# A change to a kernel

A Trainium2 kernel in Tile. Each change is traced through the code before it is run; then its result is given, and at the end why.

## The inputs

From the reference program:

~~~python
D_MODEL = 1024
BATCH = 1
SEQ = 256
DEPTH = 1
GRID_W = 64
CTX_LEN = 256
ATT_HEADS = 8
ATT_KV_HEADS = 2
ATT_GROUP = ATT_HEADS // ATT_KV_HEADS
ATT_HEAD_DIM = 64
ATT_WIDTH = ATT_HEADS * ATT_HEAD_DIM
ATT_KV_WIDTH = ATT_KV_HEADS * ATT_HEAD_DIM
WINDOW = 128
BLOCK = 128
ROPE_BASE = 10000.0
HG_WIDTH = D_MODEL // 2
HG_EXPAND = 128
HG_HEADS = HG_WIDTH // HG_EXPAND
CHUNK = 64
D_FF = 2816
N_MOD = 9
IN_WIDTH = ATT_WIDTH + 2 * ATT_KV_WIDTH + 5 * HG_WIDTH + 2 * D_MODEL
EPS = 1e-6
NEG_INF = -1e30
DEPTH_2 = 2
Q_BLOCK = 128
NEG_INF_2 = -1e30
LN_EPS = 1e-5
RMS_EPS = 1e-6
MLA_HEADS = 4
MLA_Q_RANK = 256
MLA_KV_RANK = 128
MLA_NOPE = 64
MLA_ROPE = 32
MLA_V = 64
ROPE_THETA = 10000.0
SB_HEADS = 4
SB_DIM = 64
SW_Q_HEADS = 8
SW_KV_HEADS = 2
SW_DIM = 64
SW_WINDOW = 128
DF_HEADS = 4
DF_DIM = 32
DF_VDIM = 2 * DF_DIM
A_WIDTH = MLA_HEADS * MLA_V
B_WIDTH = SB_HEADS * SB_DIM
C_WIDTH = SW_Q_HEADS * SW_DIM
D_WIDTH = DF_HEADS * DF_VDIM
N_BRANCH = 4
N_EXPERTS = 32
TOP_K = 2
def setup_inputs(seed=0):
    out = dict(first_inputs(seed))
    for name, value in second_inputs(seed + 1).items():
        if name != "x":
            out[name + "_2"] = value
    return out
def setup_inputs(seed=0):
    import zlib
    import numpy as np
    out = dict(_drawn_inputs(seed))
    spreads = {}
    factors = {'norm_pre': 3.391,
     'norm_post': 3.667,
     'attn_sink': 8.0,
     'hgrn_lb_fwd': 4.74,
     'hgrn_lb_bwd': 3.657,
     'hgrn_norm': 4.477,
     'mla_q_norm_2': 8.0,
     'mla_kv_norm_2': 8.0,
     'sw_sinks_2': 7.076,
     'df_lq1_2': 5.989,
     'df_lk1_2': 4.456,
     'df_lq2_2': 8.0,
     'df_lk2_2': 8.0,
     'df_subln_2': 8.0,
     'b_gate_2': 8.0,
     'ln1_b_2': 2.895,
     'ln2_b_2': 3.519}
    for name, (base, spread) in spreads.items():
        noise = np.random.default_rng([zlib.crc32(name.encode()), seed]).standard_normal(out[name].shape)
        drawn = base * np.exp(spread * noise) if base else spread * noise
        out[name] = __import__('jax').numpy.asarray(drawn.astype(out[name].dtype))
    for name, factor in factors.items():
        out[name] = (out[name] * factor).astype(out[name].dtype)
    return out
~~~

## The kernel

This version passes the check below. Parts that the changes do not touch are left out, as marked.

~~~python
import math
from collections import deque
from contextlib import ExitStack
import numpy as np
import concourse.bass as bass
import concourse.tile as tile
from concourse import mybir
FT = mybir.dt.float32
FR = mybir.dt.float32r
I32 = mybir.dt.int32
AF = mybir.ActivationFunctionType
OP = mybir.AluOpType
AX = mybir.AxisListType
PSUM = bass.MemoryType.PSUM
D = 1024
DT = 8
S = 256
FF = 2816
FT_N = 22
CAP = 32
ETB = 2
QUADS = 8
RING3 = 10
RING4 = 3
SHARED = 13
class Weights:
    def __init__(self, nc):
        self.nc = nc
        self.seq = []
        self.free = {"raw": deque(), "split": deque()}
        self.loaded = self.ready = self.taken = 0
        self.raw, self.parts, self.held, self.out = {}, {}, {}, []
        self.names = 0
        self.end = {}
    def add(self, ap, split=True, end=None):
        self.add_units([ap[i] for i in range(ap.shape[0])], split, end)
    def add_units(self, aps, split=True, end=None):
        self.seq += [(a, split) for a in aps]
        if end:
            self.end[end] = len(self.seq)
    def slots(self, kind, pool, n, until=None, **tag):
        for _ in range(n):
            self.free[kind].append((pool, f"{kind}{self.names}", self.end[until] if until else 1 << 30, tag))
            self.names += 1
# ... lines 45 to 52 left out
        kind, slot = self.held.pop(i)
# ... lines 54 to 65 left out
    def _prepare(self):
        nc = self.nc
        self._load()
        while self.ready < self.loaded:
            i = self.ready
            if self.seq[i][1]:
# ... lines 72 to 75 left out
                lo = slot[0].tile([128, 1024], FR, name=slot[1] + "l", **slot[3])
# ... lines 77 to 91 left out
    def more(self, out=None):
# ... lines 93 to 97 left out
def build(tc, A, out):
    nc = tc.nc
    es = ExitStack()
    V, SC, PE, GP = nc.vector, nc.scalar, nc.tensor, nc.gpsimd
    E = es.enter_context
    const = E(tc.tile_pool(name="const", bufs=1))
    psum = E(tc.tile_pool(name="psum", bufs=4, space=PSUM))
    st = Weights(nc)
    def pmm(tag="mm"):
        return psum.tile([128, 512], FT, name=tag, tag=tag, bufs=4)
# ... lines 108 to 111 left out
    def add(o, a, b):
        tt(o, a, b, OP.add)
    def copy_act(o, a):
        SC.activation(o, a, AF.Copy)
    def split(hi, lo, x):
        SC.activation(hi, x, AF.Copy)
        V.tensor_tensor(out=lo, in0=x, in1=hi, op=OP.subtract)
    def mm3(o, lh, ll, rh, rl, first, last):
        PE.matmul(o, lhsT=lh, rhs=rh, start=first, stop=False)
        PE.matmul(o, lhsT=lh, rhs=rl, start=False, stop=False)
        PE.matmul(o, lhsT=ll, rhs=rh, start=False, stop=last)
    def rsqrt(pool, v, n):
        t = pool.tile([128, n], I32, name="rs_t", bufs=2)
        y = pool.tile([128, n], FT, name="rs_y", bufs=4)
        w = pool.tile([128, n], FT, name="rs_w", bufs=2)
        V.tensor_scalar(t, v.bitcast(I32), 1, None, op0=OP.logical_shift_right)
        V.tensor_scalar(y.bitcast(I32), t, -1.0, float(0x5F3759DF), op0=OP.mult, op1=OP.add)
        for _ in range(3):
            V.scalar_tensor_tensor(w, y, -0.5, v, op0=OP.mult, op1=OP.mult)
            V.tensor_tensor(out=w, in0=w, in1=y, op=OP.mult)
            V.scalar_tensor_tensor(y, w, 1.5, y, op0=OP.add, op1=OP.mult)
        return y
# ... lines 134 to 136 left out
        V.tensor_scalar(t, v.bitcast(I32), 1, None, op0=OP.logical_shift_right)
# ... lines 138 to 145 left out
    GP.dma_start(out=cols, in_=A["cols"])
    ident = const.tile([128, 128], FT, name="ident")
    GP.dma_start(out=ident, in_=A["ident"])
    X = const.tile([128, 2, D], FT, name="X")
# ... lines 150 to 158 left out
    own = Weights(nc)
# ... lines 160 to 183 left out
    for d in range(DT):
# ... lines 185 to 188 left out
    st.add(A["w_out"], end="mixer")
    st.add(A["f2_in"])
    st.add(A["f2_out"], end="ffn2")
    for l in range(2):
        for n in ("ta", "fm_sw", "tb", "fm_df", "fm_sb", "fm_kr", "mla"):
            if n == "ta":
                st.add(A[n][l][0:2], "pool")
                st.add(A[n][l][2:])
            else:
                st.add(A[n][l])
# ... lines 199 to 208 stand in the diff
    st.slots("split", spl.enter_context(tc.tile_pool(name="splitp", bufs=1)), 2, "merge0")
    b1 = ExitStack()
    p1 = b1.enter_context(tc.tile_pool(name="p1", bufs=1))
    sel = p1.tile([128, 2], FT, name="sel")
    GP.dma_start(out=sel, in_=A["sel"])
    for i in range(2):
        SC.dma_start(out=X[:, i, :], in_=A["x"][i * 128:(i + 1) * 128, :])
    pc = ExitStack()
    pC = pc.enter_context(tc.tile_pool(name="pC", bufs=1, side="right"))
    C = pC.tile([128, 2, D], FT, name="C")
    for i in range(2):
        SC.dma_start(out=C[:, i, :], in_=A["ctx"][i * 128:(i + 1) * 128, :])
    tok = [X[:, 0, :], X[:, 1, :], C[:, 0, :], C[:, 1, :]]
    f = ExitStack()
    pf = f.enter_context(tc.tile_pool(name="pf", bufs=1))
    st.slots("raw", pf, 4, "first", tag="hid2", bufs=12)
    st.slots("split", pf, 4, "first", tag="hid2", bufs=12)
# ... lines 226 to 233 left out
    def ada_step(n, half, tag="ax"):
        if half == 0:
            ada_P[n] = pmm(tag)
        P = ada_P[n]
# ... lines 238 to 252 left out
        V.tensor_tensor(out=mod[:, 4 * n:4 * n + 4, :], in0=P2[:, 0:8].rearrange("p (a b) -> p a b", b=2),
                        in1=cols[:, OB + 4 * n:OB + 4 * n + 4, None].to_broadcast([128, 4, 2]), op=OP.add)
# ... lines 255 to 265 left out
    def bcast_rows(dst, c, scale=1.0):
# ... lines 267 to 272 left out
    def gate_rows(pool, i, r, w):
# ... lines 274 to 276 left out
        G = pool.tile([128, D], FT, name="G", bufs=1)
        bcast_rows(G, c, ROOT)
        return G
    def diagonal(pool, c):
        d = pool.tile([128, 128], FT, name="diag", bufs=3)
        SC.activation(d, ident, AF.Copy, scale=c)
        return d
# ... lines 284 to 290 left out
    def tile_T(x, emit, scale=None):
        for h in range(2):
            P = pmm("ax")
            P4 = P.rearrange("p (a b) -> p a b", a=4)
            for b in range(4):
                PE.matmul(P4[:, b, :], lhsT=x[:, 512 * h + 128 * b:512 * h + 128 * b + 128],
                          rhs=ident if scale is None else scale, start=True, stop=True)
            emit(4 * h, P4)
    def affine(o, p, g, b, act):
        if act:
            SC.activation(o, p, AF.Identity, bias=b, scale=g)
        else:
            V.tensor_scalar(o, p, g, b, op0=OP.mult, op1=OP.add)
    def affine_T(pool, x, i, dst, g, b, scale):
        sl = slice(128 * i, 128 * i + 128)
        def emit(d0, P):
            h = pool.tile([128, 4, 128], FT, name="h32t", bufs=2)
            for c in range(4):
                affine(h[:, c, :], P[:, c, :], g(d0 + c), b(d0 + c), d0 == 0)
            hi, lo = (dst[k][:, d0:d0 + 4, sl] for k in ("hi", "lo"))
# ... lines 311 to 316 left out
    def normed(pool, x, bufs=2):
        ss = pool.tile([128, 1], FT, name="ss", bufs=4)
        y = pool.tile([128, D], FT, name="xn", bufs=bufs)
        SC.activation(y, x, AF.Square, accum_out=ss)
        V.tensor_scalar(ss, ss, D * 1e-6, None, op0=OP.add)
        r = rsqrt1(pool, ss)
        V.tensor_scalar(y, x, r, None, op0=OP.mult)
# ... lines 324 to 335 left out
                GP.tensor_scalar(dst["hi"][:, d, :], h, 1.0, None, op0=OP.mult)
            else:
                V.tensor_copy(dst["hi"][:, d, :], h)
            V.tensor_tensor(out=dst["lo"][:, d, :], in0=h, in1=dst["hi"][:, d, :], op=OP.subtract)
        transposed_rows(ys, emit)
    class Post:
        def __init__(self, pool, x, G, y=None):
            self.pool, self.x, self.G = pool, x, G
            self.y = pool.tile([128, D], FT, name="py", bufs=2) if y is None else y
            self.sum_to = y is not None
            self.ss = pool.tile([128, 2], FT, name="pss", bufs=4)
        def half(self, h, P):
            sl = slice(512 * h, 512 * h + 512)
            y = self.y[:, sl]
            if self.sum_to:
                V.tensor_tensor(out=y, in0=P, in1=y, op=OP.add)
                P = y
            scr = self.pool.tile([128, 512], FT, name="pscr", bufs=1)
            SC.activation(scr, P, AF.Square, accum_out=self.ss[:, h:h + 1])
            (GP if self.sum_to else V).tensor_tensor(out=y, in0=P, in1=self.G[:, sl], op=OP.mult)
# ... lines 356 to 363 left out
    xT = [pf.tile([128, 2, 512], FT, name="xT", tag="Y", bufs=4) for _ in range(DT // 2)]
    ys = [normed(pf, t, 4) for t in tok]
    def rows_of(r):
        def keep(d, P):
            (copy_act if d % 2 else V.tensor_copy)(xT[d // 2][:, d % 2, 256 * r:256 * r + 256], P[:, :256])
# ... lines 369 to 381 left out
                GP.tensor_scalar(hT["hi"][:, d, :], xd, 1.0, None, op0=OP.mult)
            else:
                copy_act(hT["hi"][:, d, :], xd)
            V.tensor_tensor(out=hT["lo"][:, d, :], in0=xd, in1=hT["hi"][:, d, :], op=OP.subtract)
# ... lines 386 to 392 left out
        P = []
# ... lines 394 to 403 left out
        V.tensor_tensor(out=hd, in0=P[1][:, :n], in1=g, op=OP.mult)
# ... lines 405 to 418 left out
    P = [pmm() for _ in range(4)]
# ... lines 420 to 426 left out
    def swiglu_out(hs, ts, held=0, after=lambda u: None):
# ... lines 428 to 458 left out
    V.tensor_tensor(out=lbm, in0=lbz[:, :, 0, :], in1=lbz[:, :, 1, :], op=OP.max)
    V.tensor_tensor(out=lbe, in0=lbz, in1=lbm[:, :, None, :].to_broadcast([128, 2, 2, 4]), op=OP.subtract)
    SC.activation(lbe, lbe, AF.Exp)
    V.tensor_tensor(out=lbm, in0=lbe[:, :, 0, :], in1=lbe[:, :, 1, :], op=OP.add)
    V.reciprocal(lbm, lbm)
    V.tensor_tensor(out=lbc[:, :, 0, :], in0=lbe[:, :, 0, :], in1=lbm, op=OP.mult)
# ... lines 465 to 468 left out
        SC.dma_start(out=crow[r], in_=A["crows"][r:r + 1, :].to_broadcast([128, D]))
# ... lines 470 to 474 left out
    held = []
# ... lines 476 to 493 left out
    for j in range(2, FT_N):
        hs.append(swiglu_in(pf, hT, 512, 12))
        mod_tiles(mod_in(j))
        if j == 10:
            Y = [pf.tile([128, D], FT, name="y1", tag="Y", bufs=4) for _ in range(4)]
# ... lines 499 to 510 left out
    for r in range(2):
        ts = range(2 * r, 2 * r + 2)
        G = gate_rows(pf, 0, r, 0.5)
        posts = {t: Post(pf, tok[t], G, Y[t]) for t in ts}
        for h, t, P in swiglu_out(hs, ts, after=first_rows if r else (lambda u: mod_tiles(mod_last(u)))):
# ... lines 516 to 524 left out
    GP.dma_start(out=rows, in_=A["rows1"].to_broadcast([128, 520]))
# ... lines 526 to 530 left out
        return pt.tile(list(shape), dt, name="s2", tag="s2", bufs=7)
    t = s2()
    GP.dma_start(out=t[:, :384], in_=A["hsuf"])
    GP.tensor_scalar(Ms, t[:, :384].rearrange("p (a b) -> p a b", a=3), 1.0, None, op0=OP.mult)
    GP.tensor_scalar(ghn, ghn, 0.5, None, op0=OP.mult)
# ... lines 536 to 538 left out
        P = [pmm() for _ in ts]
# ... lines 540 to 573 left out
        V.tensor_tensor(out=qT[:, h, :], in0=p[:, :256], in1=s, op=OP.mult)
# ... lines 575 to 577 left out
    for i, P in enumerate(token_major(tiles4)):
# ... lines 579 to 584 left out
        P = pmm("ax")
# ... lines 586 to 593 left out
        V.tensor_tensor(out=kd, in0=K[i], in1=kd, op=OP.mult)
# ... lines 595 to 601 left out
        for i, P in enumerate(token_major(tiles4)):
# ... lines 603 to 623 left out
        P = pmm("ax")
# ... lines 625 to 639 left out
        P = pmm("ax")
# ... lines 641 to 652 left out
    GP.dma_start(out=rope, in_=A["rope1"])
    rperm = pt.tile([128, 128], FT, name="rperm")
    GP.dma_start(out=rperm, in_=A["rperm1"])
# ... lines 656 to 660 left out
        V.tensor_tensor(out=t, in0=P2[:, :256], in1=rope[:, 1, :], op=OP.mult)
        V.tensor_tensor(out=raw, in0=raw, in1=rope[:, 0, :], op=OP.mult)
        V.tensor_tensor(out=dst, in0=raw, in1=t, op=OP.add)
# ... lines 664 to 670 left out
    raw = s2()
# ... lines 672 to 680 left out
    pa = pc2.enter_context(tc.tile_pool(name="pa", bufs=1))
    amask = pa.tile([128, 2, 128], FT, name="amask")
    GP.dma_start(out=amask, in_=A["amask1"])
    Mh = pa.tile([128, 2, 2, 512], FR, name="Mh")
    for dr in range(2):
        for half in range(2):
# ... lines 687 to 690 left out
    GP.dma_start(out=hc_m, in_=A["hcmask"])
    ksum = pa.tile([128, 4, 256], FT, name="ksum")
    GP.tensor_tensor(out=ksum, in0=kT[:, 0], in1=kT[:, 1], op=OP.add)
# ... lines 694 to 696 left out
        P = pmm("ax")
        for k in range(4):
            PE.transpose(P[:, 128 * k:128 * k + 128], o[:, 128 * k:128 * k + 128], ident)
        sl = slice(128 * i, 128 * i + 128)
        split(dst["hi"][:, :, sl], dst["lo"][:, :, sl], P.rearrange("p (a b) -> p a b", a=4))
    def attention(i):
        nm = pa.tile([128, 8], FT, name="nmax", bufs=2)
# ... lines 704 to 729 left out
        V.tensor_tensor(out=es_, in0=sink, in1=nm, op=OP.add)
        SC.activation(es_, es_, AF.Exp)
        V.tensor_tensor(out=den, in0=den, in1=es_, op=OP.add)
        V.reciprocal(den, den)
        o = pa.tile([128, 512], FT, name="oatt", tag="pr", bufs=3)
        V.tensor_tensor(out=o.rearrange("p (h d) -> p h d", h=8), in0=PO.rearrange("p (h d) -> p h d", h=8),
                        in1=den[:, :, None].to_broadcast([128, 8, 64]), op=OP.mult)
        rows_T(oaT, i, o)
        yield
    def within(i):
# ... lines 740 to 742 left out
        for half in range(2):
# ... lines 744 to 753 left out
            for l4 in range(4):
# ... lines 755 to 772 left out
                P4 = P.rearrange("p (h t) -> p h t", h=4)
# ... lines 774 to 795 left out
    for i, P in enumerate(token_major([(hx, 0), (hx, 1)])):
        g = pR.tile([128, 512], FT, name=f"hg{i}")
        SC.activation(g, P, AF.Tanh, scale=0.5)
        V.scalar_tensor_tensor(g, g, 1.0, P, op0=OP.add, op1=OP.mult)
        GP.tensor_tensor(out=g, in0=g, in1=ghn, op=OP.mult)
# ... lines 801 to 825 left out
    GP.dma_start(out=mk, in_=A["masks2"][:, 0:2, :])
    before = pk.tile([128, 128], FT, name="before")
    GP.dma_start(out=before, in_=A["masks2"][:, 3, 256:384])
    posi = pk.tile([128, 256], I32, name="posi")
    GP.dma_start(out=posi, in_=A["positions"].to_broadcast([128, 256]))
    posqi = pk.tile([128, 2], I32, name="posqi")
    GP.dma_start(out=posqi, in_=A["positions"].rearrange("o (a p) -> p (o a)", p=128))
    g_ = ExitStack()
    pg = g_.enter_context(tc.tile_pool(name="pg", bufs=1))
    st.slots("split", pg, 2, "mixer")
    G = gate_rows(pg, 1, 0, 1.0)
    ohT, mT = ({k: pg.tile([128, n, 256], FR, name=m + k) for k in ("hi", "lo")} for m, n in (("ohT", 4), ("mT", DT)))
    for i in range(2):
        o = OP_[i]
        ss = pg.tile([128, 1], FT, name="hss", bufs=2)
        scr = pg.tile([128, 512], FT, name="pscr", bufs=1)
        SC.activation(scr, o, AF.Square, accum_out=ss)
        V.tensor_scalar(ss, ss, 1.0 / 512, 1e-6, op0=OP.mult, op1=OP.add)
        V.scalar_tensor_tensor(o, o, rsqrt1(pg, ss), HG[i], op0=OP.mult, op1=OP.mult)
# ... lines 845 to 847 left out
        GP.tensor_tensor(out=a, in0=a, in1=gd, op=OP.add)
        SC.activation(mT["hi"][:, 2 * e:2 * e + 2, :], a, AF.Copy, scale=0.5)
        V.scalar_tensor_tensor(mT["lo"][:, 2 * e:2 * e + 2, :], a, 0.5, mT["hi"][:, 2 * e:2 * e + 2, :], op0=OP.mult, op1=OP.subtract)
# ... lines 851 to 854 left out
    for i, P in enumerate(token_major([(mT, 0), (mT, 1)])):
        posts[i].half(0, P)
    for i, P in enumerate(token_tiles([(mT, 0), (mT, 1)])):
# ... lines 858 to 862 left out
    c2 = E(tc.tile_pool(name="c2", bufs=1, side="right"))
# ... lines 864 to 870 left out
    iota = c2.tile([128, 64], FT, name="iota")
# ... lines 872 to 880 left out
    def tables():
# ... lines 882 to 898 left out
        c_2 = float(np.float32(np.floor((two_pi - c_1) * 2 ** 21) / 2 ** 21))
        c_3 = two_pi - c_1 - c_2
        for i in range(2):
# ... lines 902 to 905 left out
            V.tensor_scalar(kq, kq, magic, None, op0=OP.subtract)
            V.scalar_tensor_tensor(rr, kq, -c_1, ang, op0=OP.mult, op1=OP.add)
            V.scalar_tensor_tensor(rr, kq, -c_2, rr, op0=OP.mult, op1=OP.add)
            V.scalar_tensor_tensor(rr, kq, -c_3, rr, op0=OP.mult, op1=OP.add)
            if i == 0:
                V.tensor_scalar(rr, rr, math.pi / 2, None, op0=OP.add)
            V.tensor_scalar(rr, rr, 3.1415925, -3.1415925, op0=OP.min, op1=OP.max)
# ... lines 913 to 920 stand in the diff
    class Stats:
        def __init__(self, pool, name):
            self.pool = pool
            self.sums, self.sq = (pool.tile([128, 2], FT, name=n + name) for n in ("sum", "sq"))
            self.c, self.d, self.v, self.nm = (pool.tile([128, 1], FT, name=n + name) for n in ("sc", "sd", "sv", "sm"))
        def half(self, h, x, scr):
            if h == 0:
                V.tensor_scalar(self.c, self.sums[:, 0:1], -1.0 / 512, None, op0=OP.mult)
            SC.activation(scr, x, AF.Square, bias=self.c, accum_out=self.sq[:, h:h + 1])
            if h == 0:
                V.tensor_scalar(self.sq[:, 0:1], self.sq[:, 0:1], D * 1e-5, None, op0=OP.add)
        def mean(self):
            s = self.sums
            V.tensor_scalar(self.nm, s[:, 0:1], s[:, 1:2], -1.0 / D, op0=OP.add, op1=OP.mult)
        def deviation(self):
            s, d, v = self.sums, self.d, self.v
            V.tensor_scalar(d, s[:, 1:2], s[:, 0:1], 1.0 / 32, op0=OP.subtract, op1=OP.mult)
            V.tensor_scalar(v, d, d, self.sq[:, 0:1], op0=OP.mult, op1=OP.subtract)
            V.tensor_scalar(v, v, self.sq[:, 1:2], -1.0 / D, op0=OP.subtract, op1=OP.mult)
            self.r = rsqrt1(self.pool, v)
    f = ExitStack()
    pf = f.enter_context(tc.tile_pool(name="pf2", bufs=1))
    st.slots("split", pf, 2, "ffn2")
    hs = []
    for j in range(FT_N):
        hs.append(swiglu_in(pf, hx, 256, FT_N))
        if j == 4:
            G = gate_rows(pf, 2, 0, 0.5)
            tables()
    posts = [Post(pf, tok[i], G) for i in range(2)]
    xT = x_parts("x")
    for h, i, P in swiglu_out(hs, range(2), 4):
        posts[i].half(h, P)
        if h:
            posts[i].finish()
            sl = slice(128 * i, 128 * i + 128)
            tile_T(X[:, i, :], lambda d, P: split(xT["hi"][:, d:d + 4, sl], xT["lo"][:, d:d + 4, sl], P))
# ... lines 958 to 960 left out
    U = E(tc.tile_pool(name="shared", bufs=1, side="right"))
    def unit(shape, name, dt=FT):
        return U.tile([128] + list(shape), dt, name=name, tag="u", bufs=SHARED)
    DN_ALPHA = 4.0 ** 0.25
    sw_slopes = [2.0 ** (-8.0 * (i + 1) / 8) for i in range(8)]
    df_slopes = [2.0 ** (-8.0 * (i + 1) / 4) for i in range(4)]
    for l in range(2):
        L = ExitStack()
# ... lines 969 to 978 stand in the diff
        OT = [pL.tile([128, 1280], FT, name=f"o{i}") for i in range(2)]
        at = ExitStack()
        pa = at.enter_context(tc.tile_pool(name="pa2", bufs=1))
        st.slots("split", pa, 1, f"att{l}")
        def rowin(name, shape, src):
            t = pa.tile([128] + list(shape), FT, name=name)
            GP.dma_start(out=t, in_=src)
            return t
        rw = rowin("rw", [200], A["rows2"][l:l + 1, :].to_broadcast([128, 200]))
# ... lines 988 to 993 left out
        V.tensor_reduce(lam, lsc.rearrange("p (a c) -> p a c", a=2), axis=AX.X, op=OP.add)
        SC.activation(lam, lam, AF.Exp)
# ... lines 996 to 1003 left out
        for i, P in enumerate(token_major(xt2)):
            scr = pa.tile([128, 256], FT, name="scr2", bufs=2)
# ... lines 1006 to 1027 left out
        def transposed(prs):
            PT = pmm("ax")
# ... lines 1030 to 1096 left out
        for i in range(2):
# ... lines 1098 to 1130 left out
            sq = pa.tile([128, 256], FT, name="scr2", bufs=2)
# ... lines 1132 to 1242 left out
        mo = moe_es.enter_context(tc.tile_pool(name="mo", bufs=1, side="right"))
        gb = mo.tile([128, 2, D], FT, name="gb")
        gr, br = gb[:, 0, :], gb[:, 1, :]
        at = ExitStack()
        pg = at.enter_context(tc.tile_pool(name="pg2", bufs=1))
        def small(shape, name, pool=pg):
            return pool.tile([128] + list(shape), FT, name=name)
# ... lines 1250 to 1258 left out
        g1, b1_ = lncol(l, 0), lncol(l, 1)
        g2, b2 = lncol(l, 2), lncol(l, 3)
# ... lines 1261 to 1306 left out
        def add_up(i, h, P):
            x = X[:, i, 512 * h:512 * h + 512]
            V.scalar_tensor_tensor(x, x, DN_ALPHA, P, op0=OP.mult, op1=OP.add, accum_out=rows_[i].sums[:, h:h + 1])
            scr = pg.tile([128, 512], FT, name="lscr", bufs=1)
# ... lines 1311 to 1321 left out
        def ranks(v, n, name):
            m = v.shape[1]
            gt = small([m, n, n], name + "t")
            other, own = v[:, :, None, :].to_broadcast([128, m, n, n]), v[:, :, :, None].to_broadcast([128, m, n, n])
            V.tensor_tensor(out=gt, in0=other, in1=own, op=OP.subtract)
            o = 0 if n == 4 else 16
            tri_ = lower[:, o:o + n * n].rearrange("p (a b) -> p a b", a=n)
            V.tensor_tensor(out=gt, in0=gt, in1=tri_[:, None, :, :].to_broadcast([128, m, n, n]), op=OP.is_gt)
            rk = small([m, n], name + "r")
            V.tensor_reduce(rk, gt, axis=AX.X, op=OP.add)
            return rk
        zs = small([2, 32], "z")
        def logits(i):
            rows_[i].mean()
            V.scalar_tensor_tensor(zs[:, i, :], wrs[:, 0, :], rows_[i].nm, lg[i][:, 0:32], op0=OP.mult, op1=OP.add)
            rows_[i].deviation()
            nr, r = small([1], f"nr{i}"), rows_[i].r
# ... lines 1339 to 1347 stand in the diff
            gsc = small([2, 8], "gsc")
            V.tensor_tensor(out=bias_.rearrange("p (i g) e -> p i (g e)", i=2), in0=score,
                            in1=rb[:, None, :].to_broadcast([128, 2, 32]), op=OP.add)
            rk = ranks(bias_, 4, "rk")
            V.scalar_tensor_tensor(top2, rk, 1.5, bias_, op0=OP.is_lt, op1=OP.mult)
            V.tensor_reduce(gsc.rearrange("p i g -> p (i g)"), top2, axis=AX.X, op=OP.add)
            V.tensor_scalar(rk, rk, 1.5, None, op0=OP.is_lt)
            gk = ranks(gsc, 8, "gk").rearrange("p i g -> p (i g)")
            V.scalar_tensor_tensor(selx.rearrange("p i (g e) -> p (i g) e", e=4), gk[:, :, None].to_broadcast([128, 16, 4]), 0.5,
# ... lines 1357 to 1368 stand in the diff
        for i, P in enumerate(token_tiles([(mT, 0), (mT, 1)])):
# ... lines 1370 to 1377 stand in the diff
        place = small([2, 32], "place", mo)
        V.scalar_tensor_tensor(place, PP[:, 0:64].rearrange("p (a b) -> p a b", a=2), 1.0, selx, op0=OP.add, op1=OP.mult)
        PP = pmm("ax")
        for i in range(2):
            PE.matmul(PP[:, 0:32], lhsT=cnt[:, 0, :], rhs=selx[:, i, :], start=i == 0, stop=i == 1)
        most = small([32], "most", mo)
        copy_act(most, PP[:, 0:32])
        for i in range(2):
            normed_rows(i, *nr_[i])
        at.close()
        L.close()
# ... lines 1389 to 1394 stand in the diff
        pe = r4.enter_context(tc.tile_pool(name="pe", bufs=1))
        gm, gs = small([2, 32], "gm", mo), small([2, 2], "gs", mo)
        def weights():
            V.tensor_tensor(out=gm, in0=selx, in1=score, op=OP.mult)
# ... lines 1399 to 1408 stand in the diff
                groups[q] = OH.rearrange("p i e s -> p i (e s)"), {}
            def gather(q, h):
                OH, xg = groups[q]
                xg[h] = pe.tile([128, 4, 256], FT, name="xg", bufs=3)
                for b in range(0, 4, 2):
# ... lines 1414 to 1425 stand in the diff
            def prepare(p):
# ... lines 1427 to 1435 stand in the diff
                gsl = pe.tile([128, 1], FT, name="gsl", bufs=3)
                for s in range(4):
                    V.tensor_copy(gsl[32 * s:32 * s + 32, :], PT[32 * s:32 * s + 32, 256 + s:257 + s])
                quads[p] = {"ohT": ohT, "gsl": gsl, "P": pmm("ax")}
            def first(p, us):
                P, xg = quads[p]["P"], groups[p // 2][1]
                o = 128 * (p % 2)
                for u in us:
                    ws = [w13_of(p, s, u) for s in range(4)]
                    for kk in range(2):
                        k = 2 * u + kk
                        for s in range(4):
                            PE.matmul(P[32 * s:32 * s + 32, :], lhsT=xg[k // 4][:, k % 4, o + 32 * s:o + 32 * s + 32],
                                      rhs=ws[s](kk), start=k == 0, stop=k == DT - 1,
                                      tile_position=(0, 32 * s))
                    after()
            def hidden(p):
                P = quads[p]["P"]
                hs_ = pe.tile([128, 256], FT, name="ehs", bufs=2)
                SC.activation(hs_, P[:, 0:256], AF.Silu)
                V.tensor_tensor(out=hs_, in0=P[:, 256:512], in1=hs_, op=OP.mult)
                quads[p]["hs"] = hs_
            def hidden_T(p):
                PT = pmm("ax")
                for k in range(2):
                    PE.transpose(PT[:, 128 * k:128 * k + 128], quads[p]["hs"][:, 128 * k:128 * k + 128], ident)
                hT_ = pe.tile([128, 2, 128], FT, name="ehT", bufs=2)
                copy_act(hT_, PT[:, :256].rearrange("p (a b) -> p a b", a=2))
                quads[p]["hT"] = hT_
            def second(p):
                d_ = quads[p]
                d_["y"] = []
                for h in range(2):
                    P = pmm("ax")
                    ws = [w2_of(p, s, h) for s in range(4)]
                    for k in range(2):
                        for s in range(4):
                            PE.matmul(P[32 * s:32 * s + 32, :], lhsT=d_["hT"][:, k, 32 * s:32 * s + 32],
                                      rhs=ws[s](k), start=k == 0, stop=k == 1, tile_position=(0, 32 * s))
                    after()
                    yh, yl = (pe.tile([128, 512], FR, name=n, bufs=2) for n in ("yh", "yl"))
                    SC.activation(yh, P, AF.Copy, scale=d_["gsl"])
                    V.scalar_tensor_tensor(yl, P, d_["gsl"], yh, op0=OP.mult, op1=OP.subtract)
                    d_["y"].append((yh, yl))
            def combine(p):
# ... lines 1481 to 1518 stand in the diff
            return lambda k: t[:, 512 * k:512 * k + 512]
# ... lines 1520 to 1574 stand in the diff
    k, m = w.shape
    return np.ascontiguousarray(w.reshape(k // 128, 128, m // 128, 128).transpose(2, 1, 0, 3)).reshape(m // 128, 128, k)
def mov(w, n=512):
    k, m = w.shape
    w = w.reshape(k // 128, 128, m // n, n).transpose(2, 0, 1, 3).reshape(-1, 2, 128, n)
# ... lines 1580 to 1582 left out
def layout(I):
    o = {}
    o["x"] = I["x"].reshape(S, D)
    o["ctx"] = I["ctx"].reshape(S, D)
    o["ident"] = np.eye(128, dtype=np.float32)
# ... lines 1588 to 1602 left out
    at = np.cumsum([0, 512, 128, 128, 512, 512, 512, 512, 512, 1024, 1024])
# ... lines 1604 to 1628 left out
    half = 16
# ... lines 1630 to 1669 left out
    at = np.cumsum([0, 256, 128, 32, 256, 256, 256, 512, 128, 128, 256, 256, 256])
    ta, tb, fm, mla, br, gate, moe = [], [], {}, [], [], [], []
# ... lines 1672 to 1714 left out
~~~

## The check

Each version is built for the chip and then run in the instruction-level simulator with its race detector on. The run must end, and the outputs must be finite and agree with the reference within bounds. A version can fail by a data race, a semaphore race, a deadlock, NaN or inf, wrong values, a read of memory that it has not written, or a refusal by the build. The simulator fills memory that was never written with NaN and refuses most reads of bytes that still belong to an earlier tile. Tile gives a tile its slot at its first write; tiles of one tag take their slots in the order in which the code first writes them, while other ready work may be reordered; a deadlock over slots is found when the kernel is built.

## Change 1, to the kernel above

~~~diff
--- before.py
+++ after.py
@@ -199,10 +199,7 @@
         st.add(A["w_gate"][l], end=f"att{l}")
         st.add(A["w_br"][l])
         st.add(A["w_out2"][l], end=f"merge{l}")
-        order = list(range(16))
-        for p in range(QUADS):
-            order += [24 * (p + 1) + u for u in range(16) if p < QUADS - 1] + [24 * p + 16 + u for u in range(8)]
-        st.add_units([A["moe"][l, u] for u in order], False, end=f"moe{l}")
+        st.add(A["moe"][l], False, end=f"moe{l}")
     ringp = E(tc.tile_pool(name="ringp", bufs=1))
     st.slots("raw", ringp, 6)
     spl = ExitStack()
@@ -913,8 +910,16 @@
             SC.activation(cs[:, i, :], rr, AF.Sin)
         V.tensor_scalar(cs[:, 1, :], cs[:, 1, :], cols[:, OFRQ + 1:OFRQ + 2], None, op0=OP.mult)
     cosT, sinT = cs[:, 0, :], cs[:, 1, :]
+    class Halves:
+        def __init__(self, name):
+            self.t = [c2.tile([128, 4, 256], FR, name=f"{name}{h}", tag="xp", bufs=4) for h in range(2)]
+        def __getitem__(self, at):
+            p, d, t = at
+            if isinstance(d, int):
+                return self.t[d // 4][p, d % 4, t]
+            return self.t[d.start // 4][p, d.start % 4:(d.stop - 1) % 4 + 1, t]
     def x_parts(n):
-        return {k: c2.tile([128, DT, 256], FR, name=n + k, tag="x" + k) for k in ("hi", "lo")}
+        return {k: Halves(n + k) for k in ("hi", "lo")}
     def lncol(l, w):
         o = 138 + 32 * l + 8 * w
         return cols[:, o:o + 8]
@@ -969,10 +974,8 @@
         pL = L.enter_context(tc.tile_pool(name="pL", bufs=1))
         if l:
             xT = x_parts("x")
-            def keep(i):
-                sl = slice(128 * i, 128 * i + 128)
-                tile_T(X[:, i, :], lambda d, P: split(xT["hi"][:, d:d + 4, sl], xT["lo"][:, d:d + 4, sl], P))
-            second_norm(lambda i, h: None if h == 0 else keep(i))
+            with tc.tile_pool(name="pn", bufs=1) as pn:
+                norm_T(pn, xT)
             st.more()
             moe_es.close()
         xt2 = [(xT, 0), (xT, 1)]
@@ -1339,9 +1342,9 @@
             V.scalar_tensor_tensor(zs[:, i, :], zs[:, i, :], r, wrs[:, 1, :], op0=OP.mult, op1=OP.add)
             V.tensor_tensor(out=nr, in0=rows_[i].nm, in1=r, op=OP.mult)
             return nr, r
-        split_rows = []
+        sigmoid = []
         def route():
-            split_rows.append(SC.activation(zs, zs, AF.Exp, scale=-1.0))
+            sigmoid.append(SC.activation(zs, zs, AF.Exp, scale=-1.0))
             V.tensor_scalar(zs, zs, 1.0, None, op0=OP.add)
             V.reciprocal(score, zs)
             bias_, top2 = small([16, 4], "biased"), small([16, 4], "top2")
@@ -1357,12 +1360,9 @@
                                    rk, op0=OP.is_lt, op1=OP.mult)
         def normed_rows(i, nr, r):
             for h in range(2):
-                sl = slice(512 * h, 512 * h + 512)
-                x = X[:, i, sl]
-                with tc.issue_after(split_rows[0].ins) if i or h else ExitStack():
+                x = X[:, i, 512 * h:512 * h + 512]
+                with tc.issue_after(sigmoid[0].ins):
                     SC.activation(x, x, AF.Identity, bias=nr, scale=r)
-                    copy_act(xh[:, i, sl], x)
-                split_rows.append(GP.tensor_tensor(out=xl[:, i, sl], in0=x, in1=xh[:, i, sl], op=OP.subtract))
         for i, P in enumerate(token_major([(mT, 0), (mT, 1)])):
             add_up(i, 0, P)
         nr_ = []
@@ -1370,8 +1370,6 @@
             add_up(i, 1, P)
             nr_.append(logits(i))
         route()
-        xs = x_parts("s")
-        xh, xl = (xs[k].rearrange("p (i a) b -> p i (a b)", i=2) for k in ("hi", "lo"))
         PP = pmm("ax")
         PE.matmul(PP[:, 0:64], lhsT=cnt[:, 1, :], rhs=selx.rearrange("p i e -> p (i e)"), start=True, stop=False)
         PE.matmul(PP[:, 32:64], lhsT=cnt[:, 0, :], rhs=selx[:, 0, :], start=False, stop=True)
@@ -1389,6 +1387,7 @@
         spl.close()
         r4 = ExitStack()
         st.slots("raw", U, 4, f"moe{l}", tag="u", bufs=SHARED)
+        st.slots("raw", c2, 4, f"moe{l}", tag="xp", bufs=4)
         if RING4:
             st.slots("raw", r4.enter_context(tc.tile_pool(name="ring4", bufs=1)), RING4, f"moe{l}")
         st.more()
@@ -1399,10 +1398,10 @@
             V.tensor_reduce(gs[:, 0, :], gm, axis=AX.X, op=OP.add)
             V.reciprocal(gs[:, 1, :], gs[:, 0, :])
             V.tensor_tensor(out=gm, in0=gm, in1=gs[:, 1, :, None].to_broadcast([128, 2, 32]), op=OP.mult)
-        def expert_pass(place, w13_of, w2_of, after, acc):
+        def expert_pass(place, w13_of, w2_of, after, main):
             groups, quads = {}, {}
             def group(q):
-                OH = pe.tile([128, 2, 8, CAP], FR, name="OH", bufs=2)
+                OH = pe.tile([128, 2, 8, CAP], FT, name="OH", bufs=2)
                 for i in range(2):
                     V.tensor_tensor(out=OH[:, i], in0=iota[:, None, :CAP].to_broadcast([128, 8, CAP]),
                                     in1=place[:, i, 8 * q:8 * q + 8, None].to_broadcast([128, 8, CAP]), op=OP.is_equal)
@@ -1414,12 +1413,9 @@
                     P = pmm("ax")
                     for c in range(2):
                         d = 4 * h + b + c
-                        n = 0
                         for i in range(2):
-                            for part in (xh, xl):
-                                PE.matmul(P[:, 256 * c:256 * c + 256], lhsT=part[:, i, 128 * d:128 * d + 128], rhs=OH[:, i, :],
-                                          start=n == 0, stop=n == 3)
-                                n += 1
+                            PE.matmul(P[:, 256 * c:256 * c + 256], lhsT=X[:, i, 128 * d:128 * d + 128], rhs=OH[:, i, :],
+                                      start=i == 0, stop=i == 1)
                     for c in range(2):
                         d = 4 * h + b + c
                         affine(xg[h][:, b + c, :], P[:, 256 * c:256 * c + 256], g1[:, d:d + 1], b1_[:, d:d + 1], b)
@@ -1427,9 +1423,9 @@
                 OH = groups[p // 2][0][:, :, 128 * (p % 2):128 * (p % 2) + 128]
                 PT = pmm("ax")
                 for i in range(2):
-                    PE.transpose(PT[:, 128 * i:128 * i + 128], OH[:, i, :].bitcast(FT), ident)
+                    PE.transpose(PT[:, 128 * i:128 * i + 128], OH[:, i, :], ident)
                 for i in range(2):
-                    PE.matmul(PT[:, 256:260], lhsT=OH[:, i, :].bitcast(FT), rhs=gm[:, i, 4 * p:4 * p + 4],
+                    PE.matmul(PT[:, 256:260], lhsT=OH[:, i, :], rhs=gm[:, i, 4 * p:4 * p + 4],
                               start=i == 0, stop=i == 1)
                 ohT = pe.tile([128, 256], FR, name="ohT", bufs=3)
                 copy_act(ohT, PT[:, :256])
@@ -1481,38 +1477,33 @@
                 d_ = quads.pop(p)
                 for h in range(2):
                     for i in range(2):
-                        o = acc[2 * i + h] if acc else pmm("ax")
                         for n, y in enumerate(d_["y"][h]):
-                            PE.matmul(o, lhsT=d_["ohT"][:, 128 * i:128 * i + 128], rhs=y,
-                                      start=n == 0 and (p == 0 or not acc), stop=n == 1 and (p == QUADS - 1 or not acc))
-                        if not acc:
-                            x = X[:, i, 512 * h:512 * h + 512]
-                            V.scalar_tensor_tensor(x, o, 1.0 / DN_ALPHA, x, op0=OP.mult, op1=OP.add)
+                            PE.matmul(acc[2 * i + h], lhsT=d_["ohT"][:, 128 * i:128 * i + 128], rhs=y,
+                                      start=main and n == 0 and p == 0, stop=main and n == 1 and p == QUADS - 1)
             group(0)
-            if acc:
+            if main:
                 weights()
             for h in range(2):
                 gather(0, h)
             prepare(0)
-            first(0, range(4))
             for p in range(QUADS):
                 q = p // 2 + 1
+                first(p, range(4))
+                if p:
+                    combine(p - 1)
                 hidden(p)
+                if main and p == QUADS - 3:
+                    more_rounds()
                 if q < QUADS // 2:
                     if p % 2 == 0:
                         group(q)
                     gather(q, p % 2)
                 if p < QUADS - 1:
                     prepare(p + 1)
-                    first(p + 1, (0, 1))
-                if p:
-                    combine(p - 1)
                 hidden_T(p)
-                if p < QUADS - 1:
-                    first(p + 1, (2, 3))
                 second(p)
-                if acc and p in (1, QUADS - 2):
-                    residual(int(p > 1))
+                if main and p >= QUADS - 3:
+                    residual(p - QUADS + 3)
             combine(QUADS - 1)
         def taken(*_):
             t = st.take()
@@ -1520,55 +1511,88 @@
         acc = [pmm() for _ in range(4)]
         cm = small([9], "cm", mo)
         rounds = mo.tile([128, 1], I32, name="rounds")
+        V.tensor_reduce(cm[:, 7:8], most, axis=AX.X, op=OP.max)
+        V.tensor_scalar(cm[:, 0:7], iota[:, 0:7], float(CAP), cm[:, 7:8], op0=OP.mult, op1=OP.is_lt)
+        V.tensor_reduce(cm[:, 8:9], cm[:, 0:7], axis=AX.X, op=OP.add)
+        V.tensor_copy(rounds, cm[:, 8:9])
+        rest = small([2, 32], "rest", mo)
+        V.tensor_copy(rest, place)
         def residual(step):
             if step == 0:
-                V.tensor_reduce(cm[:, 7:8], most, axis=AX.X, op=OP.max)
-                V.tensor_scalar(cm[:, 0:7], iota[:, 0:7], float(CAP), cm[:, 7:8], op0=OP.mult, op1=OP.is_lt)
-                V.tensor_reduce(cm[:, 8:9], cm[:, 0:7], axis=AX.X, op=OP.add)
-                V.tensor_copy(rounds, cm[:, 8:9])
-                with tc.issue_after(split_rows[-1].ins):
-                    for i in range(2):
-                        for c, op in ((gr, OP.mult), (br, OP.add)):
-                            GP.tensor_tensor(out=X[:, i, :], in0=X[:, i, :], in1=c, op=op)
-            else:
+                for i in range(2):
+                    for c, op in ((gr, OP.mult), (br, OP.add)):
+                        V.tensor_tensor(out=X[:, i, :], in0=X[:, i, :], in1=c, op=op)
+            elif step == 1:
                 rows_of_norm(2)
-        expert_pass(place, taken, taken, st.more, acc)
-        nr = nc.values_load(rounds[0:1, 0:1], min_val=0, max_val=S // CAP - 1)
-        with tc.For_i(0, nr, 1):
-            def own(i):
-                def part(k):
-                    t = pe.tile([128, 512], FT, name="ow", bufs=1)
-                    nc.sync.dma_start(out=t, in_=A["moe"][l, i, :, 512 * k:512 * k + 512])
-                    return t
-                return part
-            V.tensor_scalar(place, place, -float(CAP), None, op0=OP.add)
-            expert_pass(place, lambda p, s, u: own(24 * p + 4 * u + s), lambda p, s, h: own(24 * p + 16 + 4 * h + s), lambda: None, None)
-        stats2 = [Stats(mo, f"b{i}") for i in range(2)]
-        scr2 = pe.tile([128, 512], FT, name="ow", bufs=1)
-        for i in range(2):
+        def more_rounds():
+            nr = nc.values_load(rounds[0:1, 0:1], min_val=0, max_val=S // CAP - 1)
+            with tc.For_i(0, nr, 1):
+                def own(i):
+                    def part(k):
+                        t = pe.tile([128, 512], FT, name="ow", bufs=1)
+                        nc.sync.dma_start(out=t, in_=A["moe"][l, i, :, 512 * k:512 * k + 512])
+                        return t
+                    return part
+                V.tensor_scalar(rest, rest, -float(CAP), None, op0=OP.add)
+                expert_pass(rest, lambda p, s, u: own(24 * p + 4 * u + s), lambda p, s, h: own(24 * p + 16 + 4 * h + s),
+                            lambda: None, False)
+        expert_pass(place, taken, taken, st.more, True)
+        sums, sq = small([2, 2], "sumb", mo), small([2, 2], "sqb", mo)
+        half_c, nm, dv, var = (small([2], n, mo) for n in ("scb", "smb", "sdb", "svb"))
+        for h in range(2):
+            for i in range(2):
+                x = X[:, i, 512 * h:512 * h + 512]
+                V.scalar_tensor_tensor(x, x, DN_ALPHA, acc[2 * i + h], op0=OP.mult, op1=OP.add, accum_out=sums[:, i, h:h + 1])
+                if h == 0:
+                    V.tensor_scalar(half_c[:, i:i + 1], sums[:, i, 0:1], -1.0 / 512, None, op0=OP.mult)
+                scr = pe.tile([128, 512], FT, name="ow", bufs=1)
+                SC.activation(scr, x, AF.Square, bias=half_c[:, i:i + 1], accum_out=sq[:, i, h:h + 1])
+        V.tensor_tensor(out=nm, in0=sums[:, :, 0], in1=sums[:, :, 1], op=OP.add)
+        V.tensor_scalar(nm, nm, -1.0 / D, None, op0=OP.mult)
+        V.tensor_tensor(out=dv, in0=sums[:, :, 1], in1=sums[:, :, 0], op=OP.subtract)
+        V.scalar_tensor_tensor(dv, dv, 1.0 / D, dv, op0=OP.mult, op1=OP.mult)
+        V.scalar_tensor_tensor(var, sq[:, :, 0], D * 1e-5, sq[:, :, 1], op0=OP.add, op1=OP.add)
+        V.tensor_tensor(out=var, in0=var, in1=dv, op=OP.subtract)
+        V.tensor_scalar(var, var, 1.0 / D, None, op0=OP.mult)
+        def norm_T(pool, xT):
+            for i in range(2):
+                SC.activation(X[:, i, :], X[:, i, :], AF.Identity, bias=nm[:, i:i + 1])
+            r = rsqrt(pool, var, 2)
+            diag = [diagonal(pool, r[:, i:i + 1]) for i in range(2)]
             for h in range(2):
-                x = X[:, i, 512 * h:512 * h + 512]
-                V.scalar_tensor_tensor(x, x, DN_ALPHA, acc[2 * i + h], op0=OP.mult, op1=OP.add, accum_out=stats2[i].sums[:, h:h + 1])
-                stats2[i].half(h, x, scr2)
-        def second_norm(then):
+                for i in range(2):
+                    sl = slice(128 * i, 128 * i + 128)
+                    P = pmm("ax")
+                    P4 = P.rearrange("p (a b) -> p a b", a=4)
+                    for b in range(4):
+                        d = 4 * h + b
+                        PE.matmul(P4[:, b, :], lhsT=X[:, i, 128 * d:128 * d + 128], rhs=diag[i], start=True, stop=True)
+                    t = pool.tile([128, 4, 128], FT, name="h32t", bufs=2)
+                    for b in range(4):
+                        affine(t[:, b, :], P4[:, b, :], g2[:, 4 * h + b:4 * h + b + 1], b2[:, 4 * h + b:4 * h + b + 1], i == 0)
+                    hi, lo = (xT[k][:, 4 * h:4 * h + 4, sl] for k in ("hi", "lo"))
+                    (V.tensor_copy if i else copy_act)(hi, t)
+                    V.tensor_tensor(out=lo, in0=t, in1=hi, op=OP.subtract)
             for i in range(2):
-                stats2[i].mean()
+                V.scalar_tensor_tensor(X[:, i, :], X[:, i, :], r[:, i:i + 1], gr, op0=OP.mult, op1=OP.mult)
+                GP.tensor_tensor(out=X[:, i, :], in0=X[:, i, :], in1=br, op=OP.add)
+        def norm_rows():
+            for i in range(2):
                 for h in range(2):
                     x, sl = X[:, i, 512 * h:512 * h + 512], slice(512 * h, 512 * h + 512)
-                    SC.activation(x, x, AF.Identity, bias=stats2[i].nm)
-                    GP.tensor_tensor(out=x, in0=x, in1=gr[:, sl], op=OP.mult)
-                stats2[i].deviation()
+                    V.scalar_tensor_tensor(x, x, nm[:, i:i + 1], gr[:, sl], op0=OP.add, op1=OP.mult)
+            r = rsqrt(mo, var, 2)
+            for i in range(2):
                 for h in range(2):
                     x, sl = X[:, i, 512 * h:512 * h + 512], slice(512 * h, 512 * h + 512)
-                    V.scalar_tensor_tensor(x, x, stats2[i].r, br[:, sl], op0=OP.mult, op1=OP.add)
-                    then(i, h)
+                    V.scalar_tensor_tensor(x, x, r[:, i:i + 1], br[:, sl], op0=OP.mult, op1=OP.add)
+                    (nc.sync if h else nc.scalar).dma_start(out=out[128 * i:128 * i + 128, sl], in_=x)
         r4.close()
         spl = ExitStack()
         if l == 0:
             st.slots("split", spl.enter_context(tc.tile_pool(name="splitp", bufs=1)), 2, "merge1")
         else:
-            second_norm(lambda i, h: nc.sync.dma_start(out=out[128 * i:128 * i + 128, 512 * h:512 * h + 512],
-                                                       in_=X[:, i, 512 * h:512 * h + 512]))
+            norm_rows()
             moe_es.close()
     es.close()
 def stat(w):
~~~

### Trace

1. The hunks in order.
- Weight order: the `order` list goes; `A["moe"][l]` streams as units 0..191.
- `Halves`: `x_parts` now gives four [128,4,256] FR tiles, tag "xp", bufs=4, in `c2`.
- Layer 1 entry: `norm_T(pn, xT)` replaces `second_norm`.
- `split_rows` is renamed `sigmoid`; `normed_rows` loses `xh`, `xl`; `x_parts("s")` goes.
- Four more raw weight slots in `c2`, tag "xp".
- `expert_pass`: `acc` argument becomes `main`; `OH` becomes FT; `gather` reads `X`; `combine` always writes `acc`; the p loop is reordered; `more_rounds()` at p=5; `residual` at p=5,6,7.
- `rounds`, `rest` are computed early; the `For_i` moves inside the main pass; new statistics; `norm_T`, `norm_rows`.

2. Does the weight order match the takes? The loop takes 16 units in `first(p, range(4))` (u outer, s inner), then 8 in `second(p)`. That is 24p+4u+s, then 24p+16+4h+s, the same indices as `own`. p=0 takes 0..23, p=3 takes 72..95, p=7 takes 168..191. Natural order fits.

3. `Halves` indexing. Slice 0:4 gives t[0][:, 0:4]; slice 4:8 gives t[1], start 0, stop 7%4+1=4. Integer d=5 gives t[1][:,1]. Each half is 4·256·4 = 4096 bytes per partition, as is a raw [128,1024] fp32 unit; four slots are 16 KiB, equal to the old "xhi" plus "xlo". The readers of `xT` in the attention part are left out.

4. Can tag "xp" deadlock? Layer 0: four halves at a time fill four slots; their readers end before the MoE. Four raw weight tiles then cycle, at most four outstanding since `st.slots` adds four entries, each ending at `moe{l}`. In layer 1 the new halves wait for weight tiles whose last readers are matmuls in `first(7)`/`second(7)`, which need nothing from `norm_T`. No cycle among the printed lines. The body of `_load` is left out.

5. Who writes `X` before `gather` reads it? `normed_rows` normalises `X` in place, on the same queue as `sigmoid[0]`, after it. `gather` then applies `g1`, `b1_` through `affine`. Both matmul operands are FT. In each bank, c=0 runs start, stop, then c=1 runs start, stop; the second start clears bits only after group 0 is complete, and both are read afterwards.

6. When does `X` get overwritten against the gathers? Main gathers: (0,0),(0,1) up front, then p=0 (1,0), p=1 (1,1), p=2 (2,0), p=3 (2,1), p=4 (3,0), p=5 (3,1); p=6 has q=4, none. `more_rounds()` stands at p=5 before `gather(3,1)`; `residual(0)` follows at the end of p=5. All reads of normalised `X`, the loop's included, precede `X*gr+br`. `residual(1)` at p=6 reloads the rows; `residual(2)` matches neither branch.

7. Does `first(p)` have its `xg`? `first(p)` needs both halves of group p//2. `first(2)` follows gathers at p=0 and 1; `first(6)` follows p=4 and 5. Complete.

8. Which tiles are live when the loop opens at p=5? Traced so far: `first(5)`, `combine(4)`, `hidden(5)`.
- "ax": quads[5]["P"] was last read in `hidden(5)`; free.
- "mm": four `acc`, never reallocated in the loop.
- "OH", bufs=2: OH2 last read in `prepare(5)` at p=4; OH3 live, read by `gather(3,1)`, `prepare(6)`, `prepare(7)`.
- "xg", bufs=3: xg(2,·) last read in `first(5)`; xg(3,0) live until `first(6)`, `first(7)`.
- "ohT", "gsl", bufs=3: quad 5 live. 
- "ehs", bufs=2: hs(5) live until `hidden_T(5)`.
- "ehT", "yh", "yl": nothing live.
The inner pass uses the same pool `pe` and the same names, so it has 1 OH slot, 2 xg slots, 2 ohT, 2 gsl, 1 ehs.

9. Does the inner pass fit "ehs", "ohT", "gsl"? hs(p) is read by `hidden_T(p)` before `hidden(p+1)`: one slot serves. ohT(p−1) is last read in `combine(p−1)`, before `prepare(p+1)`; live are p and p+1: two. gsl(p) is read in `second(p)` after gsl(p+1) is written: two. These close on live counts.

10. Does it fit "OH" with one slot? Inner `group(0)` takes it. At p=0, `group(1)` writes OH1, but OH0 is still read by `prepare(1)`, written later in the code. OH1's write on VectorE must wait for `prepare(1)`'s transposes and matmuls. `gather(1,0)` needs OH1 and writes its "ax" tiles before `prepare(1)` writes `PT = pmm("ax")` in code order. Tiles of one tag are first written in code order, so PT waits for the two P tiles of `gather(1,0)`, which wait for OH1, which waits for the readers of OH0 that write PT. The other slot holds outer OH3, released only after the loop. That is a cycle.

11. Does it fit "xg" with two slots? Inner xg(0,0), xg(0,1) take both. At p=0 `gather(1,0)` needs a third. xg(0,·) are read again by `first(1)`, at o=128, which accumulates into quads[1]["P"], an "ax" tile first written after those of `gather(1,0)`. With four "ax" slots the two gather tiles could sit unread while PT and P(1) take the others, but `hidden_T(0)` and `second(0)` come before `first(1)` in code order and need three more "ax" tiles, so PT must be released, then theirs in turn; this leg alone could be tight but is not shown to lock. Step 10 does not depend on it.

12. Could OH3 be written after the loop instead? `group(3)` is traced at p=4, its tile precedes the inner OH tiles in the tag's order, and `gather(3,0)` reads it before the loop. It holds a slot across. In the old code the loop came after `combine(7)`, with both slots free; `bufs=2` is unchanged here. The loop body is built whatever `nr` is, so the cycle is found at build.

13. PSUM flags. `acc` starts at main p=0, n=0; inner matmuls have neither flag and add where bits are set; stop is at main `combine(7)`. The Trainium skill, PSUM — Partial Sum Buffer, states a matmul without the first flag adds where the bit is set. The extra rounds add unscaled into `acc`, matching `DN_ALPHA*x + acc`. `gm` is written by `weights()` in main first.

14. Statistics. With c = −s0/512, sq0+sq1 = Σ(x−m0)² = D·var + D(μ−m0)², and μ−m0 = (s1−s0)/1024, so the excess is (s1−s0)²/D = `dv`. `var` is right, with eps D·1e-5/D. `norm_T`: (X−μ)ᵀ·diag(r), then `g2`, `b2`; rows get r·gr+br. `norm_rows` matches. `rest` is a copy of `place`, which main still reads for nothing after `group(3)`. `scr` on tag "ow", one slot, serialises only.

15. Weighing. Steps 2 to 8 and 13, 14 close, and step 9 on live counts. The fault found is step 10: `more_rounds()` at p=5 runs a full pass while outer OH3 holds one of two "OH" slots, and the inner pass needs two. It holds on every schedule and is met at build, before any value is computed. Pressure on "xg" adds to it. The forecast is a deadlock over slots found by the build.

Verdict before the run: it deadlocks (chance of passing: 14 in 100).

### Result

The version deadlocked.

~~~text
DeadlockException: Deadlock detected!
Tile OH_12443 (needed by I-12430, BassTileLoopBlock from kernel.py::1529) is waiting for a slot of tag 'OH' (without tag= or offset=, a tile's tag is its name) of pool 'pe' (bufs=2); only 1 of that tag's slots is held (by OH_12263), but this control-flow block can't start until as many are free as its body uses.
Tile raw47_14081 (needed by I-14082, InstDMACopy from kernel.py::62) is waiting for a slot of tag 'u' of pool 'shared' (bufs=13); all of that tag's slots are held by raw35_12333, raw36_12335, raw37_12349, raw38_12351, raw39_12353, raw40_12355, raw41_12365, raw42_12367, raw43_12369, raw44_12399, raw45_12401, raw46_12403, raw47_12212.
Tile raw48_14083 (needed by I-14084, InstDMACopy from kernel.py::62) is waiting for a slot of tag 'xp' of pool 'c2' (bufs=4); all of that tag's slots are held by raw48_12214, raw49_12216, raw50_12218, raw51_12228.
Tile raw52_14104 (needed by I-14105, InstDMACopy from kernel.py::62) is waiting for a slot of tag 'raw52' (without tag= or offset=, a tile's tag is its name) of pool 'ring4' (bufs=1); all of that tag's slots are held by raw52_12230.
Tile raw53_14106 (needed by I-14107, InstDMACopy from kernel.py::62) is waiting for a slot of tag 'raw53' (without tag= or offset=, a tile's tag is its name) of pool 'ring4' (bufs=1); all of that tag's slots are held by raw53_12232.
Tile raw54_14108 (needed by I-14109, InstDMACopy from kernel.py::62) is waiting for a slot of tag 'raw54' (without tag= or offset=, a tile's tag is its name) of pool 'ring4' (bufs=1); all of that tag's slots are held by raw54_12234.
Tile raw0_14126 (needed by I-14127, InstDMACopy from kernel.py::62) is waiting for a slot of tag 'raw0' (without tag= or offset=, a tile's tag is its name) of pool 'ringp' (bufs=1); all of that tag's slots are held by raw0_12244.
[cut]
~~~

## Trying a fix

Steps 8, 10 and 12: OH_12263 is outer OH3, holding one of two 'OH' slots while the loop block, line 1529, wants both for OH_12443. The raw waits, printed up to the cut, follow. A repair must drain every `pe` tile, xg, ohT, gsl and ehs included, before `more_rounds()`.

~~~diff
--- before.py
+++ after.py
@@ -1490,17 +1490,23 @@
                 q = p // 2 + 1
                 first(p, range(4))
-                if p:
+                if p - 1 in quads:
                     combine(p - 1)
                 hidden(p)
-                if main and p == QUADS - 3:
-                    more_rounds()
-                if q < QUADS // 2:
+                if p < QUADS - 4:
                     if p % 2 == 0:
                         group(q)
                     gather(q, p % 2)
-                if p < QUADS - 1:
+                if p < QUADS - 1 and p != QUADS - 3:
                     prepare(p + 1)
                 hidden_T(p)
                 second(p)
+                if p == QUADS - 3:
+                    combine(p)
+                    if main:
+                        more_rounds()
+                    group(q)
+                    for h in range(2):
+                        gather(q, h)
+                    prepare(p + 1)
                 if main and p >= QUADS - 3:
                     residual(p - QUADS + 3)
~~~

After `combine(5)` no outer OH, xg, ohT, gsl, ehs, ehT, yh or yl has a later reader, so the loop finds all its slots. Group 3 is built afterwards, before `residual(0)` changes `X`. `combine(0)` still starts `acc` and `combine(7)` still stops it. No tile is added. The remaining risk is a fault hidden behind the deadlock: accumulation across the loop. A pass is more likely than not. Chance of passing: 72 in 100.

The patched version passed the check.

The run confirms that the build now orders every instruction and that the values stay within the bounds; the patched version was not run on a chip. The patch cures the fault for the check. It gives up the overlap around p=5 in main and inner passes alike, though only the main pass holds the loop, and leaves `gather(3, 0)` no place at p=4. The try says that a repair must drain every `pe` tile. The rule asks for as many free slots per tag as the body uses for new tiles. The message prints a shortage for the loop block on "OH" alone, and draining "xg", "ohT", "gsl" and "ehs" was not tested apart from "OH".

## Why change 1 failed

The deciding rule comes from the message: a control-flow block starts only when, for each tag, as many slots are free as its body uses for new tiles. The body's `group(1)` writes its tile before `prepare(1)` reads that of `group(0)`, so it uses both "OH" slots. Before the change the loop followed the whole main pass, after `combine(QUADS - 1)`, so no `pe` tile of that pass held a slot.

On a chip. The build stops while the instructions are being ordered, so no program exists and nothing reaches a chip.

The trace in hindsight. The forecast was right. Steps 8, 10 and 12 decided it, and they hold: outer OH3 crosses the loop and leaves too few slots. Step 10 followed a cycle inside the body; the message stops the block earlier, at its entry.

Step 9 closed "ehs", "ohT" and "gsl" on live counts. Whether the entry rule would also block them is not shown. Step 11's doubt on "xg" stays open too: the patched version drains all of these at once, so its pass does not tell them apart.

Steps 3 and 4 rested on left-out lines (readers of `xT`, `_load`), and step 6 guessed what `rows_of_norm(2)` does. The patched version kept all three and passed.

To carry over. When a `For_i` is moved into the middle of a pipelined pass whose tags its body reuses, list per tag the tiles written before the loop and read after it. Check that `bufs` minus those still covers what the body uses for new tiles.
